# A change to a kernel

A Trainium2 kernel in Tile. Each change is traced through the code before it is run; then its result is given, and at the end why.

## The inputs

From the reference program:

~~~python
D_MODEL = 1024
BATCH = 1
SEQ = 512
DEPTH = 1
MEM_LEN = 256
RMS_EPS = 1e-6
SB_HEADS = 16
SB_HEAD_DIM = 64
SB_WIDTH = SB_HEADS * SB_HEAD_DIM
SB_BLOCK = 128
SSM_EXPAND = 2
SSM_INNER = SSM_EXPAND * D_MODEL
SSM_HEAD_DIM = 64
SSM_HEADS = SSM_INNER // SSM_HEAD_DIM
SSM_GROUPS = 4
SSM_STATE = 128
SSM_CONV = 4
SSM_CHUNK = 128
SSM_CONV_DIM = SSM_INNER + 2 * SSM_GROUPS * SSM_STATE
XA_HEADS = 4
XA_HEAD_DIM = D_MODEL // XA_HEADS
FFN_HIDDEN = ((8 * D_MODEL + 767) // 768) * 256
IN_SIZES = (SB_WIDTH, SB_WIDTH, SB_WIDTH, SSM_INNER, SSM_CONV_DIM, SSM_HEADS, D_MODEL, D_MODEL)
IN_WIDTH = 3 * SB_WIDTH + SSM_INNER + SSM_CONV_DIM + SSM_HEADS + 2 * D_MODEL
D_MIX = D_MODEL
ATT_HEADS = 8
ATT_KV_HEADS = 2
ATT_HEAD_DIM = 64
WINDOW = 128
ATT_BLOCK = 128
GLA_HEADS = 4
GLA_DK = 64
GLA_DV = 128
GLA_GATE_RANK = 16
GLA_TAU = 16.0
GLA_CHUNK = 64
PEER_HEADS = 8
PEER_QDIM = 256
N_KEYS = 128
N_EXPERTS = N_KEYS * N_KEYS
PEER_TOPK = 16
PEER_BLOCK = 128
NORM_EPS = 1e-6
def setup_inputs(seed=0):
    out = dict(first_inputs(seed))
    for name, value in second_inputs(seed + 1).items():
        if name != "x":
            out[name + "_2"] = value
    return out
def setup_inputs(seed=0):
    import zlib
    import numpy as np
    out = dict(_drawn_inputs(seed))
    spreads = {}
    factors = {'conv_b': 6.051,
     'g_ssm_norm': 4.271,
     'g_post_mix': 3.417,
     'g_pre_xa': 4.412,
     'g_mem': 2.973,
     'g_post_xa': 4.338,
     'g_pre_ffn': 4.05,
     'g_post_ffn': 5.765,
     'b_ada_2': 7.166,
     'norm1_w_2': 8.0,
     'attn_sinks_2': 35.856,
     'gla_gate_up_2': 2.737,
     'gla_gate_bias_2': 8.0,
     'gla_norm_w_2': 8.0,
     'norm2_w_2': 8.0,
     'peer_wq_2': 7.557,
     'peer_subkeys_2': 7.551,
     'peer_u_2': 8.0,
     'peer_v_2': 7.494,
     'final_norm_w_2': 7.352}
    for name, (base, spread) in spreads.items():
        noise = np.random.default_rng([zlib.crc32(name.encode()), seed]).standard_normal(out[name].shape)
        drawn = base * np.exp(spread * noise) if base else spread * noise
        out[name] = __import__('jax').numpy.asarray(drawn.astype(out[name].dtype))
    for name, factor in factors.items():
        out[name] = (out[name] * factor).astype(out[name].dtype)
    return out
~~~

## The kernel

This version passes the check below. Parts that the changes do not touch are left out, as marked.

~~~python
from contextlib import ExitStack
import numpy as np
import concourse.bass as bass
import concourse.tile as tile
from concourse import bacc, mybir
from concourse.bass_utils import run_bass_kernel_spmd
F32 = mybir.dt.float32
F32R = mybir.dt.float32r
BF = mybir.dt.bfloat16
I32 = mybir.dt.int32
U32 = mybir.dt.uint32
AF = mybir.ActivationFunctionType
OP = mybir.AluOpType
AX = mybir.AxisListType
PSUM = bass.MemoryType.PSUM
DRAM = bass.MemoryType.DRAM
S, D, T4 = 512, 1024, 4
EPS = 1e-6
NEG = -1e30
HID = 2816
NHID = HID // 128
TOPK = 16
NPK = 8
class Split:
    def __init__(self, hi, lo):
        self.hi, self.lo = hi, lo
    def __getitem__(self, idx):
        return Split(self.hi[idx], self.lo[idx])
class Kern:
    def __init__(self, tc, ctx, ins, out):
        self.tc, self.nc, self.I, self.out, self.pend, self.early = tc, tc.nc, ins, out, [], []
        pool = lambda **k: ctx.enter_context(tc.tile_pool(**k))
# ... lines 33 to 36 left out
        self.pa = pool(name="pa", bufs=4, space=PSUM)
        self.dp = pool(name="dram", bufs=1, space=DRAM)
        nc = self.nc
        self.ident = self.cp.tile([128, 128], F32, name="ident")
        self.negh = self.cp.tile([128, 1], F32, name="negh")
        nc.vector.memset(self.negh, -0.5)
    def big(self, pool):
        return Split(pool.tile([128, 8, 512], F32R, name="hi"), pool.tile([128, 8, 512], F32R, name="lo"))
    def open_norm(self, ctx, bufs=2):
        self.rows = ctx.enter_context(self.tc.tile_pool(name="rows", bufs=bufs, reuse_waits="tile"))
    def sub(self, out, a, b):
        self.nc.vector.tensor_tensor(out, a, b, op=OP.subtract)
    def mul(self, out, a, b):
        self.nc.vector.tensor_tensor(out, a, b, op=OP.mult)
    def add(self, out, a, b):
        self.nc.vector.tensor_tensor(out, a, b, op=OP.add)
    def stt(self, out, a, s, b, op0, op1):
        return self.nc.vector.scalar_tensor_tensor(out, a, s, b, op0=op0, op1=op1)
    def act(self, out, in_, f, **k):
        return self.nc.scalar.activation(out, in_, f, **k)
    def psum(self):
        return self.pa.tile([128, 512], F32, name="pa")
    def gsum(self):
        return self.pg.tile([128, 512], F32, name="pg")
    def row_dma(self, t, src, n, eng=None):
        (eng or self.nc.gpsimd).dma_start(t, bass.AP(tensor=src.tensor, offset=src.offset, ap=[[0, 128], [1, n]]))
    def row(self, name, eng=None):
        t = self.rows.tile([128, D], F32, name="row")
        self.row_dma(t, self.I[name], D, eng)
        return t
    def split_to(self, dst, src, scale=None):
        if scale is None:
            self.hi_last = self.act(dst.hi, src, AF.Copy)
            return self.nc.vector.tensor_tensor(dst.lo, src, dst.hi.bitcast(F32), op=OP.subtract)
        else:
            self.act(dst.hi, src, AF.Copy, scale=scale)
            self.stt(dst.lo, src, scale, dst.hi.bitcast(F32), OP.mult, OP.subtract)
    def wload(self, src, n=1024):
        s = self.wp.tile([128, 1024], F32, name="ws", bufs=4)
        self.nc.sync.dma_start(s[:, :n], src)
        return s[:, :n]
    def wsplit(self, s, pool=None, lo_pool=False, dst=None):
        pool = pool or self.wp
        n = s.shape[-1]
        if dst is not None:
            w = Split(*(t.rearrange("p a b -> p (a b)") for t in (dst.hi, dst.lo)))
        else:
            w = Split(pool.tile([128, 1024], F32R, name="wh")[:, :n], pool.tile([128, 1024], F32R, name="wl")[:, :n])
        self.split_last = self.act(w.hi, s, AF.Copy)
        eng = self.nc.gpsimd if lo_pool else self.nc.vector
        eng.tensor_tensor(w.lo, s, w.hi.bitcast(F32), op=OP.subtract)
        return w
    def weight(self, src, n=1024, pool=None, lo_pool=False):
        return self.wsplit(self.wload(src, n), pool, lo_pool)
    def mm3(self, ps, a, b, first, last):
        mm = self.nc.tensor.matmul
        mm(ps, a.hi, b.hi, start=first, stop=False)
        mm(ps, a.hi, b.lo, start=False, stop=False)
        mm(ps, a.lo, b.hi, start=False, stop=last)
    def tmode(self, ps, w, hT, m=128, nk=8, first=True, last=True):
        for k in range(nk):
            self.mm3(ps, w[:, k * m:(k + 1) * m], hT[:, k, :], first and k == 0, last and k == nk - 1)
    def staggered(self, ws, hT):
        pss = [self.gsum() for _ in ws]
        for h in range(2):
            for i, w in enumerate(ws):
                self.tmode(pss[i][:, h * 256:h * 256 + 256], w, hT[:, :, h * 256:h * 256 + 256])
                if i in (0, 1 if h else len(ws) - 1):
                    self.flush()
        return pss
    def nmode(self, ps, ws, hT, tt, k0=0, first=True, last=True):
        n = 2 * len(ws)
        for k in range(n):
            w = ws[k // 2][:, (k % 2) * 512:(k % 2 + 1) * 512]
            self.mm3(ps, hT[:, k0 + k, tt * 128:(tt + 1) * 128], w, first and k == 0, last and k == n - 1)
    def rstd(self, parts, n, pool=None):
        nc = self.nc
        ss = self.sm.tile([128, 4], F32, name="ss", bufs=6)
        for i, p in enumerate(parts):
            junk = (pool or self.rows).tile([128, p.shape[-1]], BF, name="junk", bufs=1)
            self.sq_last = self.act(junk, p, AF.Square, accum_out=ss[:, i:i + 1])
        if len(parts) == 2:
            nc.gpsimd.tensor_tensor(ss[:, 0:1], ss[:, 0:1], ss[:, 1:2], op=OP.add)
        nc.gpsimd.tensor_scalar(ss[:, 2:3], ss[:, 0:1], 1.0 / n, EPS, op0=OP.mult, op1=OP.add)
        self.pow_last = nc.gpsimd.tensor_tensor(ss[:, 3:4], ss[:, 2:3], self.negh, op=OP.pow)
        return ss[:, 3:4]
    def transpose_split(self, src, dst, tt, k0=0, nk=8):
        for h in range(0, nk, 4):
            p = self.psum()
            for j in range(4):
                self.nc.tensor.transpose(p[:, j * 128:(j + 1) * 128], src[:, (h + j) * 128:(h + j + 1) * 128], self.ident)
            self.tr_last = self.split_to(dst[:, k0 + h:k0 + h + 4, tt * 128:(tt + 1) * 128], p.rearrange("p (k t) -> p k t", k=4))
    def norm_rows(self, x, row, shift=None, keep=None):
        r = self.rstd([x], D)
        h = keep if keep is not None else self.rows.tile([128, D], F32, name="hn", bufs=2)
        self.stt_last = self.stt(h, x, r, row, OP.mult, OP.mult)
        if shift is not None:
            self.add(h, h, shift)
        return h
    def norm_T(self, x, row, dst, tt, shift=None, keep=None, wait=False):
        self.pend.append((self.norm_rows(x, row, shift, keep), dst, tt))
        if not wait:
            self.flush()
    def flush(self):
        if self.pend:
            self.transpose_split(*self.pend.pop(0))
    def post_norm(self, pss, row, x):
        r = self.rstd(pss, D)
        for i, p in enumerate(pss):
            sl = slice(i * 512, (i + 1) * 512)
            self.stt(p, p, r, row[:, sl], OP.mult, OP.mult)
            self.add(x[:, sl], x[:, sl], p)
    def log1p(self, pool, e, out, shape, tag):
        nc = self.nc
        s = pool.tile(shape, F32, name=tag + "s", bufs=1)
        q = pool.tile(shape, F32, name=tag + "q", bufs=1)
# ... lines 153 to 161 left out
def stick_breaking(K, hT, oT, wv, fill):
    tc, nc, I = K.tc, K.nc, K.I
    with ExitStack() as st:
        p1 = st.enter_context(tc.tile_pool(name="sb1", bufs=1, reuse_waits="tile"))
        p2 = st.enter_context(tc.tile_pool(name="sb2", bufs=2, reuse_waits="tile"))
        mask = p1.tile([128, 512], F32, name="sbm")
        strict = p1.tile([128, 128], F32, name="strict")
# ... lines 169 to 171 left out
        v = p1.tile([128, T4, 1024], F32, name="v")
        kls = []
        for i in range(2):
            kls.append(p1.tile([128, 2, 512], F32R, name=f"kl{i}"))
            nc.gpsimd.memset(kls[i].bitcast(F32), 0.0)
        Pt = []
        for i in range(3):
            t = p1.tile([128, 513], F32, name=f"P{i}")
# ... lines 180 to 189 left out
        def project(hp, nm):
            ps = K.gsum()
            K.tmode(ps, K.weight(I["w_" + nm][hp]), hT)
            t = p2.tile([128, 2, 512], F32R, name=nm + "2")
# ... lines 194 to 204 left out
        def weights(h):
# ... lines 206 to 209 left out
            for tb in range(4):
# ... lines 211 to 216 left out
                be = p2.tile([128, n], F32, name=f"be{tb}", bufs=3)
                om = p2.tile([128, 512], F32, name="om")
                K.act(om[:, lo:], pz[:, lo:], AF.Sigmoid, scale=-0.125)
                K.act(be, pz[:, lo:], AF.Sigmoid, scale=0.125)
                P = Pt[cnt % 3]
# ... lines 222 to 228 left out
        def turn(h, rows, scs):
            for sc in scs:
                pt = K.psum()
                for tb in range(sc, 4):
                    nc.tensor.transpose(pt[:, tb * 128:(tb + 1) * 128], rows[tb][:, sc * 128:(sc + 1) * 128], K.ident)
                w = wT[h, sc] = p2.tile([128, 512 - sc * 128], F32, name=f"wT{sc}")
                if sc % 2:
                    nc.vector.tensor_copy(w, pt[:, sc * 128:])
                else:
                    K.act(w, pt[:, sc * 128:], AF.Copy)
        def values(hp):
            po = K.gsum()
            for sc in range(4):
                for j in range(2):
                    h = 2 * hp + j
                    nc.tensor.matmul(po[half[j], sc * 128:], v[:, sc, h * 64:h * 64 + 64], wT.pop((h, sc)), start=(sc == 0), stop=(sc == 3))
            K.split_to(oT[:, hp, :], po)
# ... lines 246 to 261 left out
def ssd_steps(K, hT, p):
    tc, nc, I = K.tc, K.nc, K.I
    scr = K.dp.tile([32, 512], F32, name="scr_acs")
    scr2 = K.dp.tile([32, 4], F32, name="scr_cd")
    nat = p.tile([128, 4, 128], F32, name="nat")
    cd = p.tile([128, 32, 4], F32, name="cd")
    with tc.tile_pool(name="dtp", bufs=1, reuse_waits="tile") as pd:
        reset = pd.tile([32, 512], F32, name="reset")
        nc.gpsimd.dma_start(reset, I["reset"][:32])
        hv = pd.tile([32, 2], F32, name="hv")
        nc.gpsimd.dma_start(hv[:, 0:1], I["dt_bias"])
        nc.gpsimd.dma_start(hv[:, 1:2], I["a_log"])
        na = pd.tile([32, 1], F32, name="na")
# ... lines 275 to 279 left out
        xd = pd.tile([32, 512], F32, name="xd")
        ed = pd.tile([32, 512], F32, name="ed")
        stk = pd.tile([128, 512], F32, name="stk")
        K.act(xd, ps[:32], AF.Identity, bias=hv[:, 0:1])
        K.act(ed, xd, AF.Abs)
        K.act(ed, ed, AF.Exp, scale=-1.0)
        l1 = pd.tile([32, 512], F32, name="l1")
# ... lines 287 to 290 left out
        acs = pd.tile([32, 512], F32, name="acs")
# ... lines 292 to 308 left out
def ssd(K, hT, acc, steps, last, merge):
    scr, nat, cd = steps
    tc, nc, I = K.tc, K.nc, K.I
    with ExitStack() as st:
        p1 = st.enter_context(tc.tile_pool(name="sd1", bufs=1, reuse_waits="tile"))
        amask = p1.tile([128, 128], F32, name="amask")
        nc.gpsimd.dma_start(amask, I["ssd_mask"])
        cw = p1.tile([128, 24, 4], F32, name="cw")
        nc.gpsimd.dma_start(cw, I["conv_w"])
        cb = p1.tile([128, 24], F32, name="cb")
# ... lines 319 to 321 left out
        dskip = p1.tile([128, 32], F32, name="dskip")
        K.row_dma(dskip, I["d_skip"], 32)
        p2 = st.enter_context(tc.tile_pool(name="sd2", bufs=2, reuse_waits="tile"))
        def conv(w, f, out):
            ps = K.gsum()
            K.tmode(ps, w, hT)
            t = p2.tile([128, 512], F32, name="cv")
            K.act(t, ps, AF.Identity, scale=cw[:, f, 3:4], bias=cb[:, f:f + 1])
            for d in (1, 2, 3):
                K.stt(t[:, d:], ps[:, :512 - d], cw[:, f, 3 - d:4 - d], t[:, d:], OP.mult, OP.add)
            h = p2.tile([128, 512], F32, name="th")
            K.act(h, t, AF.Tanh)
            K.stt(out, h, 1.0, t, OP.add, OP.mult)
        def bc(ap, n):
            return ap[:, :, None].to_broadcast([128, ap.shape[1], n])
        v8 = lambda t: t.rearrange("p (e d) -> p e d", e=8)
        def front(g):
            d = {}
            d["BT"] = p2.tile([128, 512], F32, name="BT")
            d["CT"] = p2.tile([128, 512], F32, name="CT")
            d["xn"] = p2.tile([128, 4, 512], F32, name="xn")
            d["sz"] = p1.tile([128, 4, 512], F32, name="sz")
# ... lines 344 to 348 left out
            def turn(i):
                pt = K.psum()
                for c in range(4):
                    nc.tensor.transpose(pt[:, c * 128:(c + 1) * 128], xsT[i][:, c * 128:(c + 1) * 128], K.ident)
                K.act(d["xn"][:, :, i * 128:(i + 1) * 128], pt.rearrange("p (c f) -> p c f", c=4), AF.Copy)
            for i in range(4):
                xsT.append(p2.tile([128, 512], F32, name="xsT", bufs=3))
# ... lines 356 to 361 left out
            for tt in range(T4):
                ps = K.gsum()
                K.nmode(ps, ws, hT, tt)
                h = p2.tile([128, 512], F32, name="th")
# ... lines 366 to 370 left out
        def chunk(g, c, d, S0, yT, grow):
# ... lines 372 to 375 left out
            ab = p2.tile([128, 8, 128], F32, name="ab")
# ... lines 377 to 380 left out
            cbt = p2.tile([128, 256], F32, name="cbt")
            K.act(cbt[:, 128:], pc[:, 128:256], AF.Copy)
            K.mul(cbt[:, :128], pc[:, :128], amask)
            E = p2.tile([128, 8, 128], F32, name="E")
# ... lines 385 to 389 left out
            if c < 3:
                xw = p2.tile([128, 512], F32, name="xw", bufs=1)
# ... lines 392 to 394 left out
                S1 = p2.tile([128, 512], F32, name="St")
# ... lines 396 to 400 left out
            xc_ = p2.tile([128, 512], F32, name="xc")
# ... lines 402 to 405 left out
            if c > 0:
                pyo = K.psum()
                nc.tensor.matmul(pyo, CT[:, sl], S0, start=True, stop=True)
                ty = p2.tile([128, 512], F32, name="ty", bufs=1)
# ... lines 410 to 438 left out
        for g in range(4):
            nxt = front(g + 1) if g < 3 else last()
            dn = next(nxt)
            S0 = None
            yT = Split(p1.tile([128, 4, 512], F32R, name="yTh"), p1.tile([128, 4, 512], F32R, name="yTl"))
            grow = p2.tile([128, 512], F32, name="grow", bufs=1)
            K.row_dma(grow, I["g_ssm_norm"][g * 512:(g + 1) * 512], 512)
            for c in range(4):
                S0 = chunk(g, c, d, S0, yT, grow)
                next(nxt)
                K.transpose_split(d["xn"][:, c, :], yT, c, nk=4)
            branch(g, yT)
            d = dn
def nmode_pairs(K, name, nk, hT, pool, done, loads=lambda dh: None):
    ws, begun, K.early = [], [K.early] if K.early else [], []
    for dh in range(2):
# ... lines 455 to 457 left out
    def part(tt, dh):
        ps = K.gsum()
        K.nmode(ps, ws[dh], hT, tt)
        return ps
    ahead = [part(tt, 0) for tt in range(2)]
    for tt in range(T4):
        a = ahead[tt] if tt < 2 else part(tt, 0)
        if tt > 1:
            K.flush()
        done(tt, [a, part(tt, 1)])
def block1_mix(K, hT):
    tc, nc, I = K.tc, K.nc, K.I
    scr = K.dp.tile([8, 128, 512], F32, name="scr_br")
    with ExitStack() as st:
        with tc.tile_pool(name="b1x", bufs=4, reuse_waits="tile") as px, ExitStack() as sn:
            K.open_norm(sn)
            xs, wv = [], []
            def load_x(tt):
                xs.append(px.tile([128, 1024], F32, name="xt"))
                for i, eng in enumerate((nc.sync, nc.sync if tt else nc.scalar)):
                    eng.dma_start(xs[tt][:, i * 512:(i + 1) * 512], I["x"][tt * 128:(tt + 1) * 128, i * 512:(i + 1) * 512])
            load_x(0)
            nc.gpsimd.dma_start(K.ident, I["ident"])
            row = K.rows.tile([128, D], F32, name="row")
# ... lines 482 to 500 left out
        pst = st.enter_context(tc.tile_pool(name="b1s", bufs=1, reuse_waits="tile"))
        with tc.tile_pool(name="b1o", bufs=1, reuse_waits="tile") as po:
            oT = K.big(po)
            gates = {}
            def gate(m):
                pgt = K.gsum()
                K.tmode(pgt, K.weight(I["w_ga"][m]), hT)
                gates[m] = po.tile([128, 512], F32, name="gt", bufs=8)
                K.act(gates[m], pgt, AF.Tanh, scale=0.5)
            stick_breaking(K, hT, oT, wv, gate)
            steps = ssd_steps(K, hT, pst)
            for m in range(8):
                pb = K.gsum()
                K.tmode(pb, K.weight(I["w_br_att"][m]), oT)
                t = po.tile([128, 512], F32, name="am", bufs=2)
                K.stt(t, gates[m], 1.0, pb, OP.add, OP.mult)
                nc.scalar.dma_start(scr[m], t)
        def last():
            yield
            for m in range(8):
                pgt = K.gsum()
                K.tmode(pgt, K.weight(I["w_gs"][m]), hT)
                gates.append(pacc.tile([128, 512], F32, name="gs", bufs=8))
                K.act(gates[m], pgt, AF.Tanh, scale=0.5)
                t = pacc.tile([128, 512], F32, name="ga", bufs=1)
                nc.sync.dma_start(t, scr[m])
                K.stt(acc[:, m, :], gates[m], 1.0, acc[:, m, :], OP.add, OP.mult)
                K.add(acc[:, m, :], acc[:, m, :], t)
                if m % 2:
                    yield
        pacc = st.enter_context(tc.tile_pool(name="b1acc", bufs=1, reuse_waits="tile"))
        acc = pacc.tile([128, 8, 512], F32, name="acc")
        mT, gates = K.big(K.pA), []
        def merge(m, ps):
            K.stt(ps, gates[m], 1.0, ps, OP.add, OP.mult)
            K.add(acc[:, m, :], acc[:, m, :], ps)
            K.split_to(mT[:, m, :], acc[:, m, :], scale=0.5)
        ssd(K, hT, acc, steps, last, merge)
    return mT
def mem_norm(K, p, room):
    mT = Split(p.tile([128, 8, 256], F32R, name="mmh"), p.tile([128, 8, 256], F32R, name="mml"))
    row = K.row("g_mem")
    for t in range(2):
        x = room[:, t, :]
        K.nc.scalar.dma_start(x, K.I["mem"][t * 128:(t + 1) * 128, :])
        K.norm_T(x, row, mT, t, keep=x, wait=True)
    return mT
def mem_kv(K, mT, kT, v):
    I = K.I
# ... lines 550 to 553 left out
    for dh in range(2):
        pss = [K.gsum() for _ in range(2)]
        for k in range(4):
            w = K.weight(I["w_xv"][dh, k])
            for t in range(2):
                K.nmode(pss[t], [w], mT, t, k0=2 * k, first=k == 0, last=k == 3)
        for t in range(2):
            K.split_to(v[:, t, dh * 512:(dh + 1) * 512], pss[t])
def queries(K, p, hT):
    w = K.I["w_xq"]
    pss = K.staggered([K.weight(w[i]) for i in range(4)], hT)
    for h in range(4):
        q = Split(p.tile([128, 2, 512], F32R, name="xq"), K.rows.tile([128, 2, 512], F32R, name="hn", bufs=2))
# ... lines 567 to 574 left out
def cross_attention(K, p, pp, first, qs, kT, v, oT):
    nc = K.nc
    for h in range(4):
# ... lines 578 to 582 left out
        pT = Split(*(pp.tile([128, 2, 512], F32R, name="pT" + n) for n in "hl"))
        es = []
        for tt in range(T4):
# ... lines 586 to 590 left out
            s = p.tile([128, 4], F32, name="xs", bufs=4)
            nc.vector.tensor_reduce(s[:, 0:1], ps[:, :256], axis=AX.X, op=OP.max)
            nc.vector.tensor_scalar(s[:, 1:2], s[:, 0:1], -0.0625, None, op0=OP.mult)
            e = p.tile([128, 256], F32, name="xe", bufs=4)
# ... lines 595 to 608 left out
def swiglu(K, hT, side, last, done):
    tc, nc, I = K.tc, K.nc, K.I
    parts, k = [], 0
    for n in (6, 6, 5, 5):
        parts.append(list(range(k, k + n)))
        k += n
    with ExitStack() as st:
        wd = st.enter_context(tc.tile_pool(name="ffw", bufs=3, reuse_waits="tile"))
        act = K.big(K.pA)
        pa = st.enter_context(tc.tile_pool(name="ffa", bufs=1, reuse_waits="tile"))
        acc = pa.tile([128, T4, 1024], F32, name="facc")
        acts = {}
        def hidden(m, pss=None):
            if pss is None:
                pss = []
                for nm in ("w_gate", "w_up"):
                    pss.append(K.gsum())
                    K.tmode(pss[-1], K.weight(I[nm][m]), hT)
            pg_, pu = pss
            s = pa.tile([128, 512], F32, name="fs", bufs=2)
            K.act(s, pg_, AF.Silu)
            K.mul(s, s, pu)
            acts[m] = act[:, m % 8, :]
            K.split_to(acts[m], s)
            for _ in range(3):
                next(side, None)
        def down(i):
            ws = [K.weight(I["w_down"][m], pool=wd if n >= 3 else None) for n, m in enumerate(parts[i])]
            for tt in range(T4):
                pss = []
                for dh in range(2):
                    ps = K.psum()
                    cs = slice(dh * 512, (dh + 1) * 512)
                    for n, m in enumerate(parts[i]):
                        K.mm3(ps, acts[m][:, tt * 128:(tt + 1) * 128], ws[n][:, cs], n == 0, n == len(ws) - 1)
                    if i == 0:
                        K.act(acc[:, tt, cs], ps, AF.Copy)
                    else:
                        K.add(acc[:, tt, cs], acc[:, tt, cs], ps)
                if i == len(parts) - 1:
                    done(tt, [acc[:, tt, :]])
        first = K.staggered([K.weight(I[nm][m]) for m in range(2) for nm in ("w_gate", "w_up")], hT)
        for i, ms in enumerate(parts):
            for n, m in enumerate(ms):
                hidden(m, first[2 * m:2 * m + 2] if m < 2 else None)
                if n == 0 and i:
                    down(i - 1)
        last()
        down(len(parts) - 1)
def condition(K):
    K.silu_c = c = K.cp.tile([128, 3, 8], F32, name="c")
    one = K.cp.tile([128, 1], F32, name="one")
    K.nc.vector.memset(one, 1.0)
    K.ones = K.cp.tile([128, 1], F32R, name="ones")
    K.nc.vector.tensor_copy(K.ones, one)
    with K.tc.issue_after(K.hi_last.ins):
        K.nc.scalar.dma_start(c[:, 0, :], K.I["c"])
        K.act(c[:, 1, :], c[:, 0, :], AF.Silu)
def modulation(K):
    nc, I = K.nc, K.I
    K.scr_mod = scr = K.dp.tile([1, 6144], F32, name="scr_mod")
    c, ones = K.silu_c, K.ones
    hn = lambda: K.rows.tile([128, D], F32, name="hn", bufs=2)
    for s in range(6):
        a = hn()
        for k in range(8):
            w = K.wload(I["w_ada"][s, k])
            if k == 0:
                with K.tc.issue_after(K.tr_last.ins) if s == 0 else ExitStack():
                    nc.vector.tensor_scalar(a, w, c[:, 1, 0:1], None, op0=OP.mult)
            else:
                K.stt(a, w, c[:, 1, k:k + 1], a, OP.mult, OP.add)
            yield
        a = K.wsplit(a)
        b = hn()[0:1, :]
        nc.scalar.dma_start(b, I["b_ada"][s * D:(s + 1) * D][None, :])
        for i in range(2):
            ps = K.psum()
            sl = slice(i * 512, (i + 1) * 512)
            nc.tensor.matmul(ps[0:1, :], ones, a.hi[:, sl], start=True, stop=False)
            nc.tensor.matmul(ps[0:1, :], ones, a.lo[:, sl], start=False, stop=True)
            K.add(b[:, sl], b[:, sl], ps[0:1, :])
        if s in (1, 4):
            g = hn()[0:1, :]
            nc.scalar.dma_start(g, I["norm1_w" if s < 3 else "norm2_w"][None, :])
            K.stt(b, b, 1.0, g, OP.add, OP.mult)
        nc.scalar.dma_start(scr[:, s * D:(s + 1) * D], b)
        yield
def mod_row(K, i, pool=None):
    t = (pool or K.rows).tile([128, D], F32, name="row")
    K.row_dma(t, K.scr_mod[0, i * D:(i + 1) * D], D, K.nc.scalar)
    return t
def gla_gates(K, q, hT, b):
    nc, I = K.nc, K.I
    reset = q.tile([128, 512], F32, name="reset")
    nc.gpsimd.dma_start(reset, I["reset"])
    gu = q.tile([16, 256], F32, name="gu")
    nc.gpsimd.dma_start(gu, I["gate_up"])
    gb = q.tile([128, 2], F32, name="gb")
# ... lines 708 to 710 left out
    lr = q.tile([16, 512], F32, name="lr")
    K.act(lr, ps[:16], AF.Copy)
    x = q.tile([128, 2, 512], F32, name="x")
# ... lines 714 to 717 left out
    e = q.tile([128, 2, 512], F32, name="e")
    K.act(e, x, AF.Abs)
    K.act(e, e, AF.Exp, scale=-1.0)
    l = q.tile([128, 2, 512], F32, name="l")
# ... lines 722 to 726 left out
def window_attention(K, q, pq, qT, kT, vT, mixT):
    nc, I = K.nc, K.I
    mask = q.tile([128, 256], F32, name="wm")
    nc.gpsimd.dma_start(mask, I["win_mask"])
    sink = q.tile([128, 8], F32, name="sink")
# ... lines 732 to 735 left out
    v = pq.tile([128, 512], F32, name="av").rearrange("p (c f) -> p c f", c=4)
    K.act(v, pt.rearrange("p (c f) -> p c f", c=4), AF.Copy)
    for n in range(4):
        lo = 0 if n else 128
        nk = 256 - lo
        sc = q.tile([128, 8, 256], F32, name="sc")
# ... lines 742 to 750 left out
        s = q.tile([128, 5, 8], F32, name="st", bufs=2)
# ... lines 752 to 768 left out
        for sb in range(lo // 128, 2):
            pTs = []
            for kv in range(2):
# ... lines 772 to 774 left out
                pTs.append(q.tile([128, 512], F32, name="pT", bufs=4))
# ... lines 776 to 780 left out
def gla_scores(K, A, lm, zp, b, gq, gk):
    nc = K.nc
    def scores(l, r, c, put, s=(0, 128), t=(0, 128)):
        ls, rs = (slice(c * 128 + u[0], c * 128 + u[1]) for u in (s, t))
        pss = [K.psum()[:, :256].rearrange("p (i t) -> p i t", i=2)[slice(*s), :, slice(*t)] for _ in range(2)]
        for i in range(2):
            for j, ps in enumerate(pss):
                hp = slice(j * 64, j * 64 + 64)
                nc.tensor.matmul(ps[:, i, :], l[hp, i, ls], r[hp, i, rs], start=True, stop=True)
        for j, ps in enumerate(pss):
            put(A[c].rearrange("p (i j) t -> p j i t", j=2)[slice(*s), j, :, slice(*t)], ps)
    def level(li):
        w = 64 >> li
        Z = zp.tile([128, 2, 512], F32, name="Z", bufs=3)
        bl = lambda t: t.rearrange("p i (n w) -> p (i n) w", w=2 * w)
        bv, zv = bl(b), bl(Z)
        ref = bv[:, :, w - 1:w].to_broadcast([128, 512 // w, w])
        nc.gpsimd.tensor_tensor(zv[:, :, :w], ref, bv[:, :, :w], op=OP.subtract)
        nc.gpsimd.tensor_tensor(zv[:, :, w:], bv[:, :, w:], ref, op=OP.subtract)
        K.act(Z, Z, AF.Exp)
        nc.gpsimd.tensor_tensor(zv[:, :, :w], zv[:, :, :w], bl(gk)[:, :, :w], op=OP.mult)
        nc.gpsimd.tensor_tensor(zv[:, :, w:], zv[:, :, w:], bl(gq)[:, :, w:], op=OP.mult)
        return Z
    for c in range(4):
        scores(gk, gq, c, lambda o, ps: K.mul(o, ps, K.ident[:, None, :].to_broadcast([128, 2, 128])))
    Z = level(0)
    yield
    for li in range(7):
        nxt = level(li + 1) if li < 6 else None
        for c in range(4):
            if li == 0:
                scores(Z, Z, c, lambda o, ps: K.act(o, ps, AF.Copy), (0, 64), (64, 128))
            else:
                n = 128 - (64 >> li)
                scores(Z, Z, c, lambda o, ps: nc.vector.copy_predicated(o, lm[:n, li:li + 1, 128 - n:].to_broadcast([n, 2, n]), ps), (0, n), (128 - n, 128))
        Z = nxt
        yield
def gla_out(K, pw, pq, A, b, gq, gk, v, sg, mixT):
    nc = K.nc
    ke = pw.tile([128, 2, 512], F32, name="Z", bufs=3)
    bc = lambda t: t.rearrange("p i (c l) -> p (i c) l", c=4)
    K.sub(bc(ke), bc(b)[:, :, 127:128].to_broadcast([128, 8, 128]), bc(b))
    K.act(ke, ke, AF.Exp)
    K.mul(ke, ke, gk)
    eb = pw.tile([128, 2, 512], F32, name="Z", bufs=3)
# ... lines 826 to 828 left out
    for c, n in ((0, 2), (2, 1)):
# ... lines 830 to 832 left out
        t = pq.tile([128, 512], F32, name="ak" if c else "aq3")
        K.act(t[:, :n * 256], pk[:, :n * 256], AF.Copy)
        kn += [t[:, i * 256:(i + 1) * 256] for i in range(n)]
    for c in range(3):
        St.append(pq.tile([128, 2, 2, 128], F32, name=f"aq{c}"))
# ... lines 838 to 848 left out
    for c in range(4):
# ... lines 850 to 858 left out
        sq = pw.tile([128, 4, 128], F32, name="pT", bufs=4)
        pv = po.rearrange("p (h e) -> p h e", h=4)
        K.act(sq, pv, AF.Square)
        s = pw.tile([128, 2, 4], F32, name="gs", bufs=2)
# ... lines 863 to 867 left out
        if c:
            K.transpose_split(last, mixT, c - 1, k0=4, nk=4)
        yield
        last = sq.rearrange("p h e -> p (h e)")
    K.transpose_split(last, mixT, 3, k0=4, nk=4)
    yield
def block2_mix(K, p, hT, gv, mixT):
    tc, nc, I = K.tc, K.nc, K.I
    with ExitStack() as st:
        b = p.tile([128, 2, 512], F32, name="b")
        gq = p.tile([128, 2, 512], F32, name="gq")
        gk = p.tile([128, 2, 512], F32, name="gk")
        A = [p.tile([128, 4, 128], F32, name=f"A{c}") for c in range(4)]
        lm = p.tile([128, 7, 128], I32, name="lm")
        nc.gpsimd.dma_start(lm, I["gla_masks"])
        gw = p.tile([128, 128], F32, name="gw")
        K.row_dma(gw, I["gla_norm_w"], 128)
        nc.vector.tensor_scalar(gw, gw, 0.5, None, op0=OP.mult)
        with ExitStack() as sw:
            pq = sw.enter_context(tc.tile_pool(name="wap", bufs=1, reuse_waits="tile"))
            def proj(w, out, scale=1.0):
                ps = K.gsum()
                K.tmode(ps, K.weight(w), hT)
                K.act(out, ps, AF.Copy, scale=scale)
                return out
            aq = lambda n: pq.tile([128, 512], F32, name=n)
            with tc.tile_pool(name="glp", bufs=1, reuse_waits="tile") as pg_:
# ... lines 895 to 901 left out
            pw = sw.enter_context(tc.tile_pool(name="wsc", bufs=1, reuse_waits="tile"))
# ... lines 903 to 905 left out
            def gates(tt):
                ps = K.gsum()
                K.nmode(ps, ws, hT, tt)
                if tt % 2 == 0:
                    room.append(K.wp.tile([128, 1024], F32, name="ws", bufs=4).rearrange("p (c h e) -> p c h e", c=2, h=4))
                t = room[-1][:, tt % 2]
                ps = ps.rearrange("p (h e) -> p h e", h=4)
                K.act(t, ps, AF.Tanh, scale=0.5)
                K.stt(t, t, 1.0, ps, OP.add, OP.mult)
                K.mul(t, t, gw[:, None, :].to_broadcast([128, 4, 128]))
                sg.append(t)
# ... lines 917 to 928 left out
            for c in range(4):
                next(out)
                pss.append(K.gsum())
                K.nmode(pss[c], ws[c % 2], mixT, c // 2, last=False)
            ws[0].append(K.weight(I["w_out"][0, 2]))
            next(out)
    return ws, pss
NTOK = 384
TB = 32
GR = 5
NST = 84
PS = 2.2
PM = 0.95
SS = 1.54
GA = 3.0
RA = 0.9
EA = 30
MIX = "AADA"
GB = 0.93
LAST = 2
NE = 128
def top16(K, sc, tv, ti):
    nc = K.nc
    nc.vector.max(tv[:, 0:8], sc)
    nc.vector.max_index(ti[:, 0:8], tv[:, 0:8], sc)
    nc.vector.match_replace(sc, tv[:, 0:8], sc, -3e38)
    nc.vector.max(tv[:, 8:16], sc)
    nc.vector.max_index(ti[:, 8:16], tv[:, 8:16], sc)
class Peer:
    def __init__(self, K, x, hT, h3):
        self.K, self.x, self.hT, self.h3, self.gt, self.left, self.us, self.sels, self.sT = K, x, hT, h3, {}, None, {}, {}, {}
    def queries(self, p):
        K, nc, I = self.K, self.K.nc, self.K.I
        sk = p.tile([128, 16, 128], F32, name="sk", bufs=1)
# ... lines 963 to 965 left out
        for f in range(17):
            if f < 16:
# ... lines 968 to 972 left out
                q[f] = p.tile([128, 512], F32, name="pq")
# ... lines 974 to 980 left out
            sc = p.tile([128, T4, 128], F32, name="psc")
# ... lines 982 to 984 left out
    def gates(self, w, tt):
        K, nc = self.K, self.K.nc
        tv, ti, io = self.tv, self.ti, self.io
        cand = w.tile([128, 8, 128], F32, name="oh")[:, :, :80]
        v2 = tv[:, tt, :, :].rearrange("p (h z) k -> p h z k", z=2)
        pair = lambda o, a, b, sh: K.add(o, v2[:, :, 0, a].to_broadcast(sh), v2[:, :, 1, b].to_broadcast(sh))
        pair(cand[:, :, 0:16], slice(0, 1), slice(0, 16), [128, 8, 16])
        K.add(cand[:, :, 16:72].rearrange("p h (a b) -> p h a b", a=7), v2[:, :, 0, 1:8, None].to_broadcast([128, 8, 7, 8]), v2[:, :, 1, None, 0:8].to_broadcast([128, 8, 7, 8]))
        pair(cand[:, :, 72:80], slice(8, 16), slice(0, 1), [128, 8, 8])
        bv = w.tile([128, 8, TOPK], F32, name="bv")
        bp = w.tile([128, 8, TOPK], U32, name="bp")
        tif = w.tile([128, 16, TOPK], F32, name="tif")
# ... lines 997 to 1001 left out
        pos = w.tile([128, 4, 8, TOPK], U32, name="pos")
# ... lines 1003 to 1012 left out
        sel = w.tile([128, 3, 128], F32, name="sel", bufs=2)
        for z in range(2):
            t = tif.rearrange("p (h z) k -> p z h k", z=2)[:, z, :, None, :]
            T = w.tile([128, 8, 128], F32, name="oh").rearrange("p h (k j) -> p h k j", j=8)
            K.act(T, t[:, :, :, 0:8].to_broadcast([128, 8, TOPK, 8]), AF.Copy)
            yield
            for i, n in ((3, 8), (2, 4), (1, 2), (0, 1)):
                bits = w.tile([128, 8, TOPK], U32, name="bits", bufs=2)
# ... lines 1021 to 1029 left out
        s = w.tile([128, 2, 8], F32, name="gsum")
# ... lines 1031 to 1035 left out
    def choose(self, w):
        K, nc = self.K, self.K.nc
        yield from self.gates(w, 3)
        sel = self.sels.pop(3)
        f = w.tile([128, 4, 128], F32, name="pos")
# ... lines 1041 to 1048 left out
    def turn(self, w, tt):
        K = self.K
        pt = K.psum()
        for i in range(3):
            K.nc.tensor.transpose(pt[:, i * 128:(i + 1) * 128], self.sels[tt][:, i, :], K.ident)
        self.sT[tt] = w.tile([128, 3, 128], F32, name="sT", bufs=2)
        K.act(self.sT[tt], pt[:, :384].rearrange("p (i t) -> p i t", i=3), AF.Copy)
    def matrix(self, w, n):
        K, nc = self.K, self.K.nc
        tt, t0 = divmod(4 * n, 128)
        sT, cs = self.sT[tt], range(t0, t0 + 4)
        o1 = w.tile([128, 4, 128], F32, name="o1", bufs=4)
        o2 = w.tile([128, 4, 128], F32, name="o2", bufs=4)
# ... lines 1062 to 1075 left out
        if t0 == 0:
            self.G = K.pA.tile([128, 128, TB], F32, name="G", tag="lo" if block % 2 else "hi")
# ... lines 1078 to 1081 left out
    def gather(self, p):
        K, nc, I = self.K, self.K.nc, self.K.I
        rows = []
        def load():
            z, k = divmod(len(rows), 128)
            if z < 2:
                r = p.tile([128, D], F32, name="gr", bufs=GR)
                table = I["u_rows"] if z == 0 else I["peer_v"].rearrange("b a d -> (b a) d")
                nc.gpsimd.indirect_dma_start(out=r, out_offset=None, in_=table, in_offset=bass.IndirectOffsetOnAxis(ap=self.idx[:, z, k:k + 1], axis=0))
                rows.append(r)
            elif len(rows) < 258:
                rows.append(p.tile([128, D], F32, name="gr", bufs=GR))
                K.row_dma(rows[-1], I["final_norm_w"] if len(rows) > 257 else K.scr_mod[0, 5 * D:6 * D], D, nc.sync)
# ... lines 1095 to 1100 left out
        hid = p.tile([128, 128], F32, name="hid3", bufs=1)
# ... lines 1102 to 1113 left out
    def load_u(self, e):
        if e < NE and e not in self.us:
            self.us[e] = self.K.wload(self.K.I["peer_u"][e])
    def split_u(self, e):
        if e < NE and not isinstance(self.us[e], Split):
            self.us[e] = self.K.wsplit(self.us[e])
    def up(self, e):
        ps = self.K.gsum()
        self.K.tmode(ps[:, :NTOK], self.us.pop(e), self.hT[:, :, :NTOK])
        return ps
    def active(self, p, ps):
        t = p.tile([128, NTOK], F32, name="hid", bufs=4)
        self.K.act(t, ps[:, :NTOK], AF.Gelu)
        return t
    def gates_in(self, p, e, bufs=2):
        g = e // 4
        if g not in self.gt:
            self.gt[g] = p.tile([128, NTOK // TB, 4, TB], F32, name="gt", bufs=bufs)
            self.K.nc.sync.dma_start(self.gt[g], self.scr_g[:, :, 4 * g:4 * g + 4, :].rearrange("c p b t -> p c b t"))
    def gate(self, p, e, t):
        K = self.K
        v = lambda a: a.rearrange("p (c t) -> p c t", t=TB)
        K.mul(v(t), v(t), self.gt[e // 4][:, :, e % 4, :])
        a = Split(p.tile([128, NTOK], F32R, name="ah", bufs=6), p.tile([128, NTOK], F32R, name="al", bufs=6))
        K.split_to(a, t)
        return a
    def down(self, es, hs, vs, first=False, last=False):
        for tt in range(3):
            for dh in range(2):
                for i in range(len(es)):
                    self.K.mm3(self.acc[tt][dh], hs[i][:, tt * 128:(tt + 1) * 128], vs[i][:, dh * 512:(dh + 1) * 512], first and i == 0, last and i == len(es) - 1)
            if last:
                self.finish(tt, self.acc[tt])
    def finish(self, tt, parts, y=None):
        K = self.K
        y = self.pe.tile([128, D], F32, name="gr", bufs=GR) if y is None else y
        n = D // len(parts)
        for i, a in enumerate(parts):
            sl = slice(i * n, (i + 1) * n)
            K.mul(y[:, sl], a, self.grow[:, sl])
            K.add(y[:, sl], y[:, sl], self.x[:, tt, sl])
            if i + 1 == len(parts):
                self.store()
        r = K.rstd([y[:, i * n:(i + 1) * n] for i in range(len(parts))], D, self.pe)
        self.left = tt, y, r
    def store(self, parts=1):
        if self.left:
            tt, y, r = self.left
            n = D // parts
            for i in range(parts):
                sl = slice(i * n, (i + 1) * n)
                self.K.stt(y[:, sl], y[:, sl], r, self.frow[:, sl], OP.mult, OP.mult)
                (self.K.nc.scalar if i else self.K.nc.sync).dma_start(self.K.out[tt * 128:(tt + 1) * 128, sl], y[:, sl])
    def run(self):
        K, x = self.K, self.x
        tc, nc, I = K.tc, K.nc, K.I
        scr_h = K.dp.tile([NST, 128, NTOK], F32, name="scr_h")
        self.scr_g = K.dp.tile([NTOK // TB, 128, 128, TB], F32, name="scr_g")
        with ExitStack() as st:
            pk = st.enter_context(tc.tile_pool(name="pek", bufs=1, reuse_waits="tile"))
            self.io = pk.tile([128, 128], F32, name="io")
            nc.scalar.dma_start(self.io, I["iota"])
            self.acc3 = pk.tile([128, D], F32, name="acc3")
            self.idx = pk.tile([128, 2, 128], I32, name="idx")
            self.g3 = pk.tile([128, 128], F32, name="g3")
            self.dot = pk.tile([128, 128], F32, name="dot")
            pu = st.enter_context(tc.tile_pool(name="peu", bufs=3, reuse_waits="tile"))
            self.pe = pg_ = st.enter_context(tc.tile_pool(name="peg", bufs=1, reuse_waits="tile"))
            gat, done, self.known, early = self.gather(pg_), 0, False, 0
            pf = st.enter_context(tc.tile_pool(name="pef", bufs=1, reuse_waits="tile"))
            with ExitStack() as sg:
                pt = sg.enter_context(tc.tile_pool(name="pet", bufs=1, reuse_waits="tile"))
                self.tv = pt.tile([128, T4, 16, TOPK], F32, name="tv")
                self.ti = pt.tile([128, T4, 16, TOPK], U32, name="ti")
                with tc.tile_pool(name="peq", bufs=2, reuse_waits="tile") as p:
                    self.queries(p)
                w = sg.enter_context(tc.tile_pool(name="gtw", bufs=1, reuse_waits="tile"))
# ... lines 1191 to 1209 left out
                with tc.manual_schedule():
                    for e in range(first, NST):
# ... lines 1212 to 1228 left out
                        early += RA * (e >= EA)
                        while done < int(early):
                            next(gat)
                            done += 1
                        ready += PM
                        while ready >= 1:
# ... lines 1235 to 1244 left out
            pv = st.enter_context(tc.tile_pool(name="pev", bufs=3, reuse_waits="tile"))
            ring = K.big(K.pA)
            self.acc = [[K.psum(), K.psum()], [K.psum(), K.psum()], [K.gsum(), K.gsum()]]
            jobs = list(range(NST, NE)) + list(range(NST))
            nup, n = NE - NST, NE
            with tc.manual_schedule():
                loads, downs = {}, []
                def load(i):
                    if i < n:
                        e = jobs[i]
                        if i < nup:
                            self.load_u(e)
                        else:
                            loads[e, "h"] = pu.tile([128, NTOK], F32, name="hid", bufs=4)
                            nc.sync.dma_start(loads[e, "h"], scr_h[e])
                        if i > 1:
                            self.gates_in(pv, e)
                def load_v(i):
                    if i < n and (jobs[i], "v") not in loads:
                        loads[jobs[i], "v"] = K.wload(I["peer_v"][jobs[i]])
                def split_u(i):
                    if i < nup:
                        self.split_u(jobs[i])
# ... lines 1268 to 1274 left out
                for i, e in enumerate(jobs):
# ... lines 1276 to 1281 left out
                    want = early + (i + 1) * GA if i < nup else early + nup * GA + (i + 1 - nup) * GB
                    while done < min(257, int(want)):
                        next(gat, None)
                        done += 1
                    v = K.wsplit(loads[e, "v"], dst=ring[:, i % 4 * 2:i % 4 * 2 + 2, :] if i < nup else None)
                    h = self.gate(pv, e, t)
# ... lines 1288 to 1294 left out
                for _ in gat:
                    pass
                self.down(*downs[0], last=True)
                self.store(2)
def build(tc, ins, out):
    with ExitStack() as ctx:
        K = Kern(tc, ctx, ins, out)
        nc, I = K.nc, K.I
        K.pA = ctx.enter_context(tc.tile_pool(name="bufA", bufs=1, side="right"))
        mT = block1_mix(K, K.big(K.pA))
        xp = ctx.enter_context(tc.tile_pool(name="xres", bufs=1, side="right", reuse_waits="tile"))
        x = xp.tile([128, T4, 1024], F32, name="x")
        K.pB = ctx.enter_context(tc.tile_pool(name="bufB", bufs=1, reuse_waits="tile"))
        with ExitStack() as sn:
            K.open_norm(sn)
            with ExitStack() as sl, ExitStack() as sr:
                pm = sr.enter_context(tc.tile_pool(name="memT", bufs=1, side="right", reuse_waits="tile"))
                hT = K.big(K.pB)
                rows = []
                def loads(dh):
                    rows.append(K.row("g_pre_xa" if dh else "g_post_mix", eng=nc.scalar))
                    for tt in (2 * dh, 2 * dh + 1):
                        nc.scalar.dma_start(x[:, tt, :], I["x"][tt * 128:(tt + 1) * 128, :])
                def done(tt, pss):
                    K.post_norm(pss, rows[0], x[:, tt, :])
                    K.norm_T(x[:, tt, :], rows[1], hT, tt, wait=True)
                with tc.tile_pool(name="b1w", bufs=4, reuse_waits="tile") as wp2:
                    nmode_pairs(K, "w_mix_out", 8, mT, wp2, done, loads)
                p = sl.enter_context(tc.tile_pool(name="xap", bufs=2, reuse_waits="tile"))
                qs = queries(K, p, hT)
                pkv = sl.enter_context(tc.tile_pool(name="kv", bufs=1, reuse_waits="tile"))
                mmT = mem_norm(K, pm, pkv.tile([128, 2, 1024], F32, name="kT"))
                first = [next(qs), next(qs)]
                kT = pkv.tile([128, 8, 256], F32R, name="kT")
                kT = [Split(kT[:, 4 * i:4 * i + 4], K.rows.tile([128, 4, 256], F32R, name="row")) for i in range(2)]
                v = Split(*(pkv.tile([128, 2, 1024], F32R, name="v" + n) for n in "hl"))
                mem_kv(K, mmT, kT, v)
                oT = K.big(K.pA)
                sr.close()
                pp = sl.enter_context(tc.tile_pool(name="xpt", bufs=2, side="right", reuse_waits="tile"))
                cross_attention(K, p, pp, first, qs, kT, v, oT)
                sl.close()
                condition(K)
                rows2 = K.row("g_post_xa"), K.row("g_pre_ffn")
                hT2 = K.big(K.pB)
                def done(tt, pss):
                    K.post_norm(pss, rows2[0], x[:, tt, :])
                    K.norm_T(x[:, tt, :], rows2[1], hT2, tt, wait=True)
                with tc.tile_pool(name="xaw", bufs=4, reuse_waits="tile") as wp2:
                    nmode_pairs(K, "w_xo", 8, oT, wp2, done)
            row4 = K.row("g_post_ffn")
            def done(tt, parts):
                r = K.rstd(parts, D)
                K.stt(parts[0], parts[0], r, row4, OP.mult, OP.mult)
                K.add(x[:, tt, :], x[:, tt, :], parts[0])
                K.norm_T(x[:, tt, :], nxt[1], nxt[0], tt, shift=nxt[2], keep=parts[0], wait=True)
                if tt > 1:
                    K.flush()
            pr = sn.enter_context(tc.tile_pool(name="row3", bufs=1, reuse_waits="tile"))
            nxt = []
            swiglu(K, hT2, modulation(K), lambda: nxt.extend((K.big(K.pB), mod_row(K, 1), mod_row(K, 0, pr))), done)
            hT = nxt[0]
        with tc.tile_pool(name="b2p", bufs=1, reuse_waits="tile") as p:
            gv = p.tile([128, T4, 512], F32, name="gv")
            ws = [K.weight(K.I["w_gv"][0, k]) for k in range(4)]
            for tt in range(T4):
                ps = K.gsum()
                K.nmode(ps, ws, hT, tt)
                K.act(gv[:, tt, :], ps, AF.Copy)
                if tt:
                    K.flush()
            mixT = K.big(K.pA)
            ws, begun = block2_mix(K, p, hT, gv, mixT)
        with ExitStack() as sn:
            K.open_norm(sn, 3)
            gate, scale, shift = mod_row(K, 2), mod_row(K, 4), mod_row(K, 3)
            hT = K.big(K.pB)
            h3 = ctx.enter_context(tc.tile_pool(name="h3", bufs=1, side="right", reuse_waits="tile")).tile([128, D], F32, name="h3")
            def add(tt, pss):
                for i, ps in enumerate(pss):
                    sl = slice(i * 512, (i + 1) * 512)
                    K.mul(ps, ps, gate[:, sl])
                    K.add(x[:, tt, sl], x[:, tt, sl], ps)
                K.norm_T(x[:, tt, :], scale, hT, tt, shift=shift, keep=h3 if tt == 3 else None, wait=True)
            with tc.tile_pool(name="b2w", bufs=4, reuse_waits="tile") as wp2:
                for dh in range(2):
                    ws[dh] += [K.weight(I["w_out"][dh, k], pool=wp2) for k in range(len(ws[dh]), 4)]
                for tt in range(T4):
                    pss = begun[2 * tt:2 * tt + 2] or [K.gsum() for _ in range(2)]
                    for dh in range(2):
                        k0 = 4 if tt < 2 else 0
                        K.nmode(pss[dh], ws[dh][k0 // 2:], mixT, tt, k0=k0, first=tt > 1)
                        if dh == 0 and tt > 1:
                            K.flush()
                    add(tt, pss)
        Peer(K, x, hT, h3).run()
def _tpan(w):
    k, n = w.shape
    return w.reshape(k // 128, 128, n // 128, 128).transpose(2, 1, 0, 3).reshape(n // 128, 128, k)
def _npan(w):
    k, n = w.shape
    return w.reshape(k // 256, 2, 128, n // 512, 512).transpose(3, 0, 2, 1, 4).reshape(n // 512, k // 256, 128, 1024)
def consts():
    i = np.arange(128)
    f = lambda m: np.ascontiguousarray(m).astype(np.float32)
    c = {"ident": f(np.eye(128)), "strict": f(i[None, :] < i[:, None])}
    c["sb_mask"] = f(np.concatenate([np.zeros((128, 384)), i[None, :] >= i[:, None]], 1))
# ... lines 1402 to 1412 left out
def layout(inp):
# ... lines 1414 to 1445 left out
    o["w_gq"], o["w_gk"] = _tpan(w[:, 768:1024]), _tpan(w[:, 1024:1280])
    o["w_gv"], o["w_gg"] = _npan(w[:, 1280:1792]), _npan(w[:, 1792:2304])
    o["w_glr"] = w[:, 2304:].reshape(8, 128, 16).transpose(1, 0, 2).reshape(128, 128)
    o["gate_up"] = a["gla_gate_up_2"][0]
# ... lines 1450 to 1461 left out
def kernel(**inputs):
    arrays = layout(inputs)
    nc = bacc.Bacc("TRN2", target_bir_lowering=False, num_devices=1, dynamic_dma_scratch_size=2048)
    ins, feed = {}, {}
    for n, v in arrays.items():
        feed[f"in_{n}"] = v
        ins[n] = nc.dram_tensor(f"in_{n}", v.shape, mybir.dt.from_np(v.dtype), kind="ExternalInput").ap()
    out = nc.dram_tensor("out", (S, D), F32, kind="ExternalOutput").ap()
    with tile.TileContext(nc) as tc:
        build(tc, ins, out)
    r = run_bass_kernel_spmd(nc, [feed], core_ids=[0])
    return r.results[0]["out"].reshape(1, S, D)
~~~

## The check

Each version is built for the chip and then run in the instruction-level simulator with its race detector on. The run must end, and the outputs must be finite and agree with the reference within bounds. A version can fail by a data race, a semaphore race, a deadlock, NaN or inf, wrong values, a read of memory that it has not written, or a refusal by the build. The simulator fills memory that was never written with NaN and refuses most reads of bytes that still belong to an earlier tile. Tile gives a tile its slot at its first write; tiles of one tag take their slots in the order in which the code first writes them, while other ready work may be reordered; a deadlock over slots is found when the kernel is built.

## Change 1, to the kernel above

~~~diff
--- before.py
+++ after.py
@@ -1351,12 +1351,15 @@
                 if tt > 1:
                     K.flush()
             pr = sn.enter_context(tc.tile_pool(name="row3", bufs=1, reuse_waits="tile"))
-            nxt = []
-            swiglu(K, hT2, modulation(K), lambda: nxt.extend((K.big(K.pB), mod_row(K, 1), mod_row(K, 0, pr))), done)
+            nxt, wgv = [], []
+            def last():
+                nxt.extend((K.big(K.pB), mod_row(K, 1), mod_row(K, 0, pr)))
+                wgv.extend(K.weight(I["w_gv"][0, k]) for k in range(3))
+            swiglu(K, hT2, modulation(K), last, done)
             hT = nxt[0]
         with tc.tile_pool(name="b2p", bufs=1, reuse_waits="tile") as p:
             gv = p.tile([128, T4, 512], F32, name="gv")
-            ws = [K.weight(K.I["w_gv"][0, k]) for k in range(4)]
+            ws = wgv + [K.weight(I["w_gv"][0, 3])]
             for tt in range(T4):
                 ps = K.gsum()
                 K.nmode(ps, ws, hT, tt)
~~~

### Trace

1. The hunks, in order.
 - `nxt, wgv = [], []` adds a Python list.
 - The lambda becomes `def last()`, which does the same `nxt.extend(...)` and then makes three `K.weight(I["w_gv"][0, k])`. Each takes a "ws" slot (`bufs=4`) and one slot each of tags "wh" and "wl" in `K.wp`.
 - `ws = wgv + [K.weight(I["w_gv"][0, 3])]` leaves one weight to be made inside "b2p". Shapes stay [128, 1024].

2. Names. `build` has `nc, I = K.nc, K.I`, so `I` resolves. `wgv.extend` consumes its generator at the call, so three weights exist when `last()` returns. `done` reads `nxt[0]`, `nxt[1]` and `nxt[2]`, filled by the first line as before. Indices 0, 1, 2 and then 3 cover the panels in `nmode` order. This closes.

3. Does `last()` still see a complete `scr_mod`? `modulation` yields 9 times for each of 6 sections, 54 in all; `hidden` advances it 3 times for each of 22 m, so 66 calls. It is exhausted before `last()`, and nothing in that order moved.

4. Lifetimes. `swiglu` ends with `last()` and then `down(len(parts) - 1)`. Each new hi/lo pair is first written at `last()`, before any weight of `down(3)`. It is last read by `K.nmode(ps, ws, hT, tt)` at tt = 3 in "b2p". So three "wh" and three "wl" slots are held right across `down(3)`.

5. `down(3)` by hand: `parts[3]` is m = 17..21, five weights. `pool=wd if n >= 3 else None` sends n = 0, 1, 2 to `K.wp` and only n = 3, 4 to `wd`. All five are made before the tt loop, and every `ps` of every tt reads all five. So `K.wp` must hold 3 + 3 = 6 "wh" tiles at once.

6. How many slots does `K.wp` have? Its creation lies in the left-out lines 33 to 36. The printed uses bound it. `staggered` holds four weights, so at least 4 are needed. The explicit `bufs=4` on "ws" suggests a different pool default. In `block2_mix`, `ws[0].append(...)` adds a fifth `w_out` weight beside four others whose creation is left out, so 5 is plausible.

7. Upper bound from space, in bytes per partition, during `stick_breaking`:
 - `hT` in `K.pA`: 32768.
 - `oT` 32768, "gt" 8 x 2048 = 16384, "am" 4096.
 - "nat" 2048 and "cd" 512, made after that pool closes, so not counted.
 - "sbm" 2048, "strict" 512, "v" 16384, "kl" 2 x 4096, "P" 3 x 2052 = 6156.
 - "q2" and "k2", if `project` serves both: 2 x 2 x 4096 = 16384.
 - "be" 3 x 5120 = 15360 (if tb spans (tb+1) x 128 keys), "om" 4096, "wT" 2 x 5120 = 10240.
 - "ident" 512, "ws" 16384.

 The sum is 182284. Each `K.wp` slot adds 8192 for "wh" plus "wl". The Trainium skill gives 224 KiB active per partition; with the kernel's 2048 bytes of DMA scratch, 227328 remain. Five slots come to 223244 and six to 231436. The latter does not fit, and left-out tiles only add. One correction to the list: "b1s" is opened before "b1o", and `ssd_steps` takes "nat" from it after `stick_breaking`, so leaving "nat" and "cd" out only lowers the sum. Two terms rest on left-out lines, but they point to at most five slots.

8. With five slots: the new weights hold three, n = 0 and n = 1 of `down(3)` take the other two once earlier hidden weights are released, and n = 2 needs a sixth. Can a slot come back? The n = 0 and 1 slots return only after matmuls of tt = 3, which cannot start until earlier groups, each of which also reads n = 2, give back the four "pa" slots. The `wgv` slots return only after `nmode` over `hT`. That `hT` is `nxt[0]`, written through `done(tt, [acc[:, tt, :]])`, which follows the matmuls of `down(3)`. So n = 2 waits for `wgv`, `wgv` for `nmode`, `nmode` for `hT`, and `hT` for n = 2. With four slots the cycle closes one weight sooner.

9. Could the scheduler evade it by writing `wgv` later? Tiles of one tag are first written in code order, and `wgv` precedes n = 2 in both tags. No reordering helps.

10. Staging "ws": each load is freed once its `wsplit` has read it, so four slots are no obstacle for `wgv`. Values and engine operands are unchanged in kind.

11. Weighing: the only fault found is the slot cycle of step 8, met on every schedule while slots are allotted at build time. It rests on `K.wp` having fewer than six slots, which the byte sum supports without the unseen line. The forecast is a deadlock reported by the build.

Verdict before the run: it deadlocks (chance of passing: 12 in 100).

### Result

The version deadlocked.

~~~text
DeadlockException: Deadlock detected!
Tile wh_10523 (needed by I-10525, InstActivation from kernel.py::56) is waiting for a slot of tag 'wh' (without tag= or offset=, a tile's tag is its name) of pool 'w' (bufs=5); all of that tag's slots are held by wh_10493, wh_10499, wh_10505, wh_10511, wh_10517.
Tile ws_11028 (needed by I-11029, InstDMACopy from kernel.py::76) is waiting for a slot of tag 'ws' (without tag= or offset=, a tile's tag is its name) of pool 'w' (bufs=4); all of that tag's slots are held by ws_10521, ws_10767, ws_10932, ws_10996.
Tile pa_10635 (needed by I-10636, InstMatmult from kernel.py::93) is waiting for a slot of tag 'pa' (without tag= or offset=, a tile's tag is its name) of pool 'pa' (bufs=4); all of that tag's slots are held by pa_10539, pa_10556, pa_10587, pa_10604.
If the tiles on a line above must be live at the same time, raise bufs= for their tag or give some of them another tag.
  line 1473, in kernel: with tile.TileContext(nc) as tc:
~~~

## Trying a fix

Step 8 found it: `wh_10493`, `wh_10499` and `wh_10505` are `wgv`, `wh_10511` and `wh_10517` are n = 0 and 1 of `down(3)`, and `wh_10523` is n = 2, the sixth in `bufs=5`. The ws and pa lines follow. The repair must leave `down(3)` three slots.

~~~diff
--- before.py
+++ after.py
@@ -1355,10 +1355,10 @@
             def last():
                 nxt.extend((K.big(K.pB), mod_row(K, 1), mod_row(K, 0, pr)))
-                wgv.extend(K.weight(I["w_gv"][0, k]) for k in range(3))
+                wgv.extend(K.weight(I["w_gv"][0, k]) for k in range(2))
             swiglu(K, hT2, modulation(K), last, done)
             hT = nxt[0]
         with tc.tile_pool(name="b2p", bufs=1, reuse_waits="tile") as p:
             gv = p.tile([128, T4, 512], F32, name="gv")
-            ws = wgv + [K.weight(I["w_gv"][0, 3])]
+            ws = wgv + [K.weight(I["w_gv"][0, k]) for k in range(2, 4)]
             for tt in range(T4):
                 ps = K.gsum()
~~~

Two early pairs plus n = 0, 1, 2 of `down(3)` make exactly five wh and five wl slots, so every matmul of `down(3)` can run and `hT` completes. Panels 2 and 3 then take slots that `down(3)` returns, for four live in `nmode`, in the same order. No bytes are added. The remaining risk is the exact fit: `done` makes no weight, and the older hidden weights do not depend on `nxt`, so they can be released. Chance of passing: 91 in 100.

The patched version passed the check.

The pass confirms that two early `w_gv` panels fit beside `down(3)`, though no chip ran it. The patch cures the slot cycle. It gives up panel 2's early split. "The repair must leave `down(3)` three slots" is too strong: `down(3)` puts two weights in `wd`, `bufs=3`, so its n = 2 could go there instead, but not in the six-weight parts, which already fill `wd`.

## Why change 1 failed

The rule that decides the case is the check's: tiles of one tag are first written in code order, so a later tile cannot overtake a waiting one, and the slots must cover all that live together. The message supplies `bufs=5`. Before the change all four `w_gv` weights were made inside "b2p", after `down(3)`, so none of them could take a slot ahead of the three of the five that `down(3)` used. The build refuses the order before anything reaches a chip.

On a chip. The build stops while the instructions are being ordered, so no program exists and nothing reaches a chip.

The trace in hindsight. The trace's forecast was right. Steps 5 and 8 decided it. Step 7's sum recounts to 182284, with 223244 for five slots and 231436 for six against 227328. One false phrase stands there: "made after that pool closes", if read of the "b1o" pool in the line before; `steps = ssd_steps(K, hT, pst)` runs inside that block, after `stick_breaking`. The same step half corrects it, and the sum does not depend on it.

The doubt over the pool's size is settled by the message. Steps 6 and 7 rested on left-out lines: the pool's creation, the four `w_out` weights, the "be" widths and the names passed to `project`. The patched version passed with two early weights, as five slots allow.

To carry over. When tiles, such as these weights, are first written earlier and held across a phase that has its own, add those held to those the phase needs from the same tag at once, and compare with `bufs`. Then check whether the held ones can be freed before that phase ends.
